# A change to a kernel

A Trainium2 kernel in raw Bass. Each change is traced through the code before it is run; then its result is given, and at the end why.

## The inputs

From the reference program:

~~~python
D_MODEL = 1024
BATCH = 1
SEQ = 512
DEPTH = 2
RW_HEADS = 8
RW_HEAD_DIM = 64
RW_WIDTH = RW_HEADS * RW_HEAD_DIM
RW_DECAY_RANK = 64
RW_ICLR_RANK = 64
RW_GATE_RANK = 128
RW_COLS = 3 * RW_WIDTH + RW_DECAY_RANK + RW_ICLR_RANK + RW_GATE_RANK
RW_GN_EPS = 64e-5
RET_HEADS = 4
RET_QK_DIM = 64
RET_V_DIM = 128
RET_QK_WIDTH = RET_HEADS * RET_QK_DIM
RET_V_WIDTH = RET_HEADS * RET_V_DIM
RET_COLS = 2 * RET_QK_WIDTH + 2 * RET_V_WIDTH
RET_CHUNK = 128
ROPE_BASE = 10000.0
SG_GROUPS = 4
SG_CHUNK = 128
SG_WIDTH = 512
SG_GROUP_DIM = SG_WIDTH // SG_GROUPS
SG_COLS = 2 * SG_WIDTH
N_BRANCH = 3
BRANCH_WIDTH = 512
GATE_COLS = N_BRANCH * D_MODEL
IN_COLS = RW_COLS + RET_COLS + SG_COLS + GATE_COLS
D_FF = 2816
CONV_WIDTH = 3
EPS = 1e-6
DEPTH_2 = 1
MEM_LEN = 256
HEAD_DIM = 64
CONV_CH = D_MODEL // 4
ATTN_HEADS = (3 * D_MODEL // 4) // HEAD_DIM
ATTN_WIDTH = ATTN_HEADS * HEAD_DIM
MIX_WIDTH = CONV_CH + ATTN_WIDTH
IN_WIDTH = 2 * CONV_CH + 3 * ATTN_WIDTH
MEM_HEADS = 4
def setup_inputs(seed=0):
    out = dict(first_inputs(seed))
    for name, value in second_inputs(seed + 1).items():
        if name != "x":
            out[name + "_2"] = value
    return out
def setup_inputs(seed=0):
    import zlib
    import numpy as np
    out = dict(_drawn_inputs(seed))
    spreads = {}
    factors = {'rw_w_up': 8.0,
     'rw_a0': 2.961,
     'rw_k_k': 3.79,
     'rw_k_a': 2.928,
     'rw_lnx_g': 2.936,
     'sg_ln_g': 3.261,
     'sg_ln_b': 5.347,
     'conv_ln_g_2': 3.464,
     'conv_ln_b_2': 4.935,
     'conv_out_g_2': 4.209,
     'xattn_norm_g_2': 8.0,
     'mem_norm_g_2': 8.0,
     'b_group_2': 26.408,
     'b_router_2': 58.08,
     'final_norm_g_2': 7.918,
     'moe_norm_g_2': 8.0}
    for name, (base, spread) in spreads.items():
        noise = np.random.default_rng([zlib.crc32(name.encode()), seed]).standard_normal(out[name].shape)
        drawn = base * np.exp(spread * noise) if base else spread * noise
        out[name] = __import__('jax').numpy.asarray(drawn.astype(out[name].dtype))
    for name, factor in factors.items():
        out[name] = (out[name] * factor).astype(out[name].dtype)
    return out
~~~

## The kernel

This version passes the check below. Parts that the changes do not touch are left out, as marked.

~~~python
from contextlib import ExitStack
import numpy as np
import concourse.bass as bass
from concourse import mybir
F32 = mybir.dt.float32
F32R = mybir.dt.float32r
ALU = mybir.AluOpType
ACT = mybir.ActivationFunctionType
AX = mybir.AxisListType
P = 128
D = 1024
S = 512
KD = D // P
DEPTH = 2
# ... lines 15 to 23 left out
DECAY = float(np.exp(-0.5))
# ... lines 25 to 32 left out
MEM_LEN = 256
# ... lines 34 to 40 left out
LCOLS = {}
# ... lines 42 to 47 left out
GCOLS = {}
# ... lines 49 to 51 left out
    GCOLS[_name] = (_n, _n + _k)
# ... lines 53 to 91 left out
def sem_set(nc, ctx, prefix, names):
    named, every = {}, []
    for n in names.split():
        n, _, k = n.partition("*")
        made = [ctx.enter_context(nc.semaphore(f"{prefix}_{n}{i if k else ''}")) for i in range(int(k or 1))]
# ... lines 97 to 102 left out
    act.activation(out, out, ACT.Exp, scale=-0.5).then_inc(sem, 1)
# ... lines 104 to 111 left out
class FrontWork:
    def __init__(self, nc, T, homes):
        def at(home, skip, name, *shape, dt=F32):
            return over(nc, home + skip * 1024, "front_" + name, *shape, dt=dt)
# ... lines 116 to 118 left out
        scaled = at(runs, 0, "scaled_a", 4, S), at(beta, 0, "scaled_b", 4, S)
        self.early_lo = lambda k: early_lo[k // 4][:, k % 4, :]
        self.scaled = lambda k: scaled[k // 4][:, k % 4, :]
# ... lines 122 to 142 left out
def front_phase(nc, T, f, stale, weights, layer, R, homes, y_ret, y_sg, back, W, rec, Q):
# ... lines 144 to 146 left out
    B = FrontWork(nc, T, homes)
# ... lines 148 to 152 left out
    with ExitStack() as ctx:
        def part(name, *shape, dt=F32):
            return ctx.enter_context(nc.sbuf_tensor(f"front_{name}_{layer}", [P, *shape], dt))
# ... lines 156 to 222 left out
                nc.gpsimd.tensor_tensor(v[:, m, :], v[:, m, :], B.rows[:, 0, :], ALU.mult).then_inc(f["scaled"], 1)
# ... lines 224 to 385 left out
        def _(act):
# ... lines 387 to 459 left out
            def grow(j):
                act.wait_ge(f["scanned"], j + 1)
                nc.scalar.activation(R.runs[:, j, :, 1:C + 1], by_chunk(B.w[:, j, :]), ACT.Exp,
                                     scale=-DECAY).then_inc(f["run_ready"], 1)
# ... lines 464 to 885 left out
        n, part = chunk_part(slot)
# ... lines 887 to 912 left out
        n, part = chunk_part(slot)
# ... lines 914 to 959 left out
        n, part = chunk_part(slot)
# ... lines 961 to 996 left out
REC_SEMS = ("operands_ready product turned turned_taken t1_done t1_taken lt_ready bt_ready masked x_ready xt_begun xt_ready "
            "step_done zeroed right_begun change_begun right_done right_taken y_begun u_done u_taken y_part change_done "
# ... lines 999 to 1005 stand in the diff
def back_chunk(n):
    if n < OUTS:
# ... lines 1008 to 1010 left out
    if n < DOWNS:
        return 16 + (n - UPS) // 2
    return 38 + (n - DOWNS) // 3
# ... lines 1014 to 1023 left out
def merge_fetch(T, sync, f, layer, i):
    o = i % 2 * 12 * P
    sync.dma_start(T.w[:, 1, o:o + 12 * P],
                   pick(T.dram["w_merge"], layer, KD * BACK_ORDER[i // KD] + i % KD)).then_inc(f["m_full"][i % 2], 16)
# ... lines 1028 to 1034 left out
def back_fetch(T, sems, layer):
    def fetch(sync, c):
        s, full = c % 2, sems["w_full"][c % 2]
        if c < 16:
            for t in range(2):
                sync.dma_start(T.w[:, s, t * KD * P:(t + 1) * KD * P],
                               pick(T.dram["w_out"], layer, 2 * (c - 12) + t)).then_inc(full, 16)
        elif c < 38:
            sync.dma_start(T.w[:, s, 0:KD * 256], pick(T.dram["ffn_up"], layer, c - 16)).then_inc(full, 16)
        else:
            sync.dma_start(T.w[:, s, 0:FT * P], pick(T.dram["ffn_down"], layer, c - 38)).then_inc(full, 16)
# ... lines 1046 to 1048 left out
class BackWork:
    def __init__(self, nc, T, home):
        def at(skip, name, *shape, dt=F32):
            return over(nc, home + int(skip * 1024), "back_" + name, *shape, dt=dt)
# ... lines 1053 to 1059 left out
        self.m_hi, self.sig = at(0, "m_hi", KD, S, dt=F32R), at(102, "sig", 2, S)
        self.made_hi, self.made_lo = at(0, "made_hi", FT, S, dt=F32R), at(44, "made_lo", FT, S, dt=F32R)
        self.sq_sum, self.x_rstd = at(102, "sq_sum", S), at(104, "x_rstd", S)
# ... lines 1063 to 1074 stand in the diff
        if n < OUTS:
            return merge_raw(T, n)
        c = back_chunk(n)
# ... lines 1078 to 1081 left out
        if n < DOWNS:
            t = (n - UPS) % 2
            return T.w[:, s, 0:KD * 256].rearrange("p (k c) -> p k c", k=KD)[:, :, t * P:t * P + P]
        k, nk = DOWN_PARTS[(n - DOWNS) % 3]
# ... lines 1086 to 1092 left out
    with nc.Block() as block:
        @block.sync
        def _(sync):
            clear(sync, stale)
            clear(sync, nxt)
            for i in range(2, 24):
                sync.wait_ge(f["w_lo"], 2 * i - 2)
                merge_fetch(T, sync, f, layer, i)
                if i == 12:
                    sync.wait_ge(q["y_taken"], NCH)
                    sync.dma_start(B.up[:, :], R.up()[:, 1, :]).then_inc(f["loaded"], 16)
                    sync.dma_start(xT[:, :, :], T.spilled if layer else T.dram["xT"]).then_inc(f["x_full"], 16)
                    fetch(sync, OUT_FIRST)
            for c in range(OUT_FIRST + 1, BACK_CHUNKS):
                sync.wait_ge(f["w_lo"], BACK_LAST[max(c - 2, OUT_FIRST - 1)] + 1)
                fetch(sync, c)
                if c == 13:
                    sync.wait_ge(f["out_done"], PAIRS)
                    clear(sync, q)
                    sync.dma_start(B.taps[:, :, :], T.dram["ffn_conv"][ds(layer, 1)].rearrange(
                        "l p j c -> p (l j) c")).then_inc(f["taps_loaded"], 16)
                    sync.dma_start(T.ng2[:, :], pick(T.dram["next_gains"], layer + 1)).then_inc(nxt["gains"], 16)
                if c == 20:
                    sync.wait_ge(f["u_hi"], KD)
                    sync.wait_ge(f["u_lo"], KD)
                    next_cols(T, sync, layer + 1)
            for s in range(2):
                sync.wait_ge(f["w_lo"], BACK_LAST[BACK_CHUNKS - 2 + s] + 1)
                next_fetch(T, sync, layer + 1, s)
        @block.gpsimd
        def _(pool):
# ... lines 1124 to 1129 left out
            for i in range(24):
                *early, last, end = tile_slots(i)
                for slot in early:
                    beneath(slot)
                low(2 * i + 2)
# ... lines 1135 to 1142 stand in the diff
        @block.tensor
        def _(pe):
# ... lines 1145 to 1221 left out
            def sum_squares(x, first):
                nc.tensor.matmul(T.ps[6][:, :], T.ones[:, :], x, start=first, stop=not first).then_inc(f["x_summed"], 1)
# ... lines 1224 to 1246 left out
            def up_first():
                pe.wait_ge(f["w_hi"], UPS + 1)
                for k in range(KD):
                    pe.wait_ge(f["u_hi"], k + 1)
# ... lines 1251 to 1254 left out
                for k in range(KD):
                    pe.wait_ge(f["u_lo"], k + 1)
# ... lines 1257 to 1259 left out
            def up_tile(j, t):
                n = UPS + 2 * j + t
                if t == 0 and j >= 2:
                    pe.wait_ge(f["made"], j - 1)
                pe.wait_ge(f["w_hi"], n + 1)
                passes(n, T.ps[2 * (j % 2) + t][:, :], *h_tiles, every, True, True).then_inc(f["done"], 1)
            def down_part(m, part):
# ... lines 1267 to 1270 left out
                if m == 0:
                    pe.wait_ge(f["made"], first_k + nk)
# ... lines 1273 to 1275 left out
            def sum_next(m):
# ... lines 1277 to 1279 left out
                else:
                    pe.wait_ge(f["x_squared"], KD + m + 1)
                    x = B.next_sq[:, m % 2, :]
                nc.tensor.matmul(T.ps[6][:, :], T.ones[:, :], x, start=(m == KD - 2),
                                 stop=(m == KD - 1)).then_inc(f["x_summed"], 1)
# ... lines 1285 to 1297 left out
            pe.wait_ge(f["x_squared"], KD)
# ... lines 1299 to 1311 left out
        def _(act):
# ... lines 1313 to 1323 left out
            def squares():
                for j in range(PAIRS):
                    act.wait_ge(f["centred"], j + 1)
                    nc.scalar.activation(B.sq[:, j, :], y_rw[:, j, :], ACT.Square).then_inc(f["squared"], 1)
            def logs():
                for j in range(PAIRS):
                    act.wait_ge(f["var_done"], j + 1)
                    nc.scalar.activation(B.rstd[:, j, :], T.ps[4 + j][:, :], ACT.Ln, bias=T.eps(GN_EPS),
                                         scale=1.0 / 64).then_inc(f["rooted"], 1)
            def roots():
                for j in range(PAIRS):
                    act.wait_ge(f["rooted"], j + 1)
                    nc.scalar.activation(B.rstd[:, j, :], B.rstd[:, j, :], ACT.Exp, scale=-0.5).then_inc(f["rooted"], 1)
# ... lines 1337 to 1339 left out
            def square_x(m, n):
                act.wait_ge(f["x_added"], n + 1)
                if m >= 2:
                    act.wait_ge(f["sq_added"], (KD - 2) * (n > m) + max(1, m - 2))
                elif n > m:
# ... lines 1345 to 1350 stand in the diff
                    f["u_hi"], 1)
            for i in range(24):
                slots = iter(tile_slots(i))
# ... lines 1354 to 1371 left out
                if i == 4:
                    act.wait_ge(f["sg_gated"], 2)
# ... lines 1374 to 1387 left out
            act.wait_ge(f["x_summed"], 2)
            rsqrt(act, f["norm_rooted"], 0, B.x_rstd[:, :], T.ps[6][:, :], 1.0 / D, T.eps(EPS))
            act.wait_ge(f["taps_loaded"], 16)
            for j in range(FT):
                s = j % 2
                for t in range(2):
                    act.wait_ge(f["done"], UPS + 2 * j + t + 1)
                    high(UPS + 2 * j + t + 2)
                    if t == 0 and j >= 2:
                        act.wait_ge(f["made"], j - 1)
                    act.wait_ge(f["scaled"], 2 * j + t + 1)
                    nc.scalar.activation(B.conv[:, 2 * s + t, :], B.un[:, 2 * s + t, :], ACT.Identity,
                                         bias=B.taps[:, j, 4 * t + 3:4 * t + 4],
                                         scale=B.taps[:, j, 4 * t + 2:4 * t + 3]).then_inc(
                                             (f["gate_taken"], f["val_taken"])[t], 1)
                act.wait_ge(f["conv_done"], j + 1)
                nc.scalar.activation(B.conv[:, 2 * s, :], B.conv[:, 2 * s, :], ACT.Silu).then_inc(f["silu_done"], 1)
            for m in range(KD):
                for part in range(3):
                    act.wait_ge(f["done"], DOWNS + 3 * m + part + 1)
                    high(DOWNS + 3 * m + part + 2)
# ... lines 1409 to 1411 left out
                if m == 0:
                    act.wait_ge(f["gains_made"], 1)
# ... lines 1414 to 1419 stand in the diff
            def low_y(part, before):
                for k in range(4):
# ... lines 1422 to 1439 left out
            def finish_front(slot):
                if slot == 4:
                    nc.vector.tensor_tensor(R.bonus[:, 3, :], R.bonus[:, 3, :], R.p[:, 11, :], ALU.mult)
                if slot in (14, 19):
                    group = (14, 19).index(slot)
                    mixed, taken = late[group]
                    nc.vector.tensor_tensor(y_sg[:, 2 + group, :], mixed, taken, ALU.mult).then_inc(f["sg_gated"], 1)
# ... lines 1447 to 1463 left out
            def add_x(m, cols):
                nc.vector.tensor_tensor(xT[:, m, cols], xT[:, m, cols], T.ps[4 + m % 2][:, cols], ALU.add).then_inc(
                    f["x_added"], 1)
            def add_square(m, n):
                dve.wait_ge(f["x_squared"], n + 1)
# ... lines 1469 to 1473 left out
            def convolve(j):
                s = j % 2
                for t in range(2):
                    c, u = B.conv[:, 2 * s + t, :], B.un[:, 2 * s + t, :]
                    dve.wait_ge(f["done"], UPS + 2 * j + t + 1)
                    nc.vector.tensor_tensor(u, T.ps[2 * s + t][:, :], B.x_rstd[:, :], ALU.mult).then_inc(f["scaled"], 1)
                    tap = lambda e: B.taps[:, j, 4 * t + e:4 * t + e + 1]
                    dve.wait_ge(f["scaled"], 2 * j + t + 1)
                    dve.wait_ge((f["gate_taken"], f["val_taken"])[t], j + 1)
# ... lines 1483 to 1486 left out
                    if t == 0:
                        st.then_inc(f["conv_done"], 1)
                    else:
                        link(st)
                dve.wait_ge(f["silu_done"], j + 1)
# ... lines 1492 to 1494 left out
                nc.vector.tensor_tensor(lo, product, hi.bitcast(F32), ALU.subtract).then_inc(f["made"], 1)
# ... lines 1496 to 1520 left out
            for m in range(KD):
                dve.wait_ge(f["done"], OUTS + m + 1)
                add_x(m, every)
                dve.wait_ge(f["u_hi"], m + 1)
                nc.vector.scalar_tensor_tensor(out=h_lo[:, m, :], in0=xT[:, m, :], scalar=gain[:, m:m + 1],
                                               in1=h_hi[:, m, :].bitcast(F32), op0=ALU.mult,
                                               op1=ALU.subtract).then_inc(f["u_lo"], 1)
# ... lines 1528 to 1530 left out
            dve.wait_ge(f["taps_loaded"], 16)
# ... lines 1532 to 1534 left out
            nc.vector.tensor_tensor(T.ng[:, :], T.ng2[:, 0:KD], T.ng2[:, KD:2 * KD], ALU.mult).then_inc(
                f["gains_made"], 1)
            dve.wait_ge(f["gains_made"], 1)
            for m in range(KD):
                dve.wait_ge(f["done"], DOWNS + 3 * m + 3)
                add_x(m, every)
                dve.wait_ge(f["z_hi"], m + 1)
                nc.vector.scalar_tensor_tensor(out=h_lo[:, m, :], in0=xT[:, m, :], scalar=T.ng[:, m:m + 1],
                                               in1=h_hi[:, m, :].bitcast(F32), op0=ALU.mult,
# ... lines 1544 to 1549 stand in the diff
        sync.dma_start(out[first:first + 32], x[other:other + 32]).then_inc(sem, 16)
def pick(dram, *index):
    ap = dram
# ... lines 1553 to 1555 left out
def next_home(nc):
    return -(-nc.sbuf_base // 32) * 32
def over(nc, home, name, *shape, dt=F32):
    return nc.alloc_sbuf_tensor_at(f"{name}_{nc.next_id()}", [P, *shape], dt, offset=home).ap()
def shared(nc, ctx, dram):
    def sb(name, *shape):
        return ctx.enter_context(nc.sbuf_tensor(name, [P, *shape], F32))
    T = Named()
    T.dram = dram
    T.xT = sb("xT", KD, S)
    T.hT_home = next_home(nc)
    T.hT = sb("hT", KD, S)
    T.w_home = next_home(nc)
    T.w = sb("w", 2, 12 * 256)
    T.ident, T.head_ones, T.ones = sb("ident", P), sb("head_ones", P), sb("ones", P)
    T.lc, T.scalars, T.g2 = sb("layer_cols", NLCOL), sb("scalars", 4), sb("gains2", NGCOL)
    T.ng = sb("next_gain", KD)
    T.eps = lambda e: T.scalars[:, (EPS, GN_EPS, LN_EPS).index(e):][:, 0:1]
    T.half_17ln2 = T.scalars[:, 3:4]
    T.ps = [ctx.enter_context(nc.psum_tensor(f"bank{i}", [P, 512], F32)) for i in range(8)]
    return T
def pick4(dram, i):
    return dram[ds(i, 1)].rearrange("l p a c -> p (l a) c")
def resident_parts(nc, ctx, T):
    T.h_hi = over(nc, T.hT_home, "h_hi", KD, S, dt=F32R)
    T.h_lo = ctx.enter_context(nc.sbuf_tensor(f"h_lo_{nc.next_id()}", [P, KD, S], F32R))
    T.ng2 = over(nc, next_home(nc) + 133 * 1024, "next_gains", 2 * KD)
    T.next_hi_home = next_home(nc) + 114 * 1024
    T.next_hi = over(nc, T.next_hi_home, "next_hi", 2, KD, P, dt=F32R)
    T.w_lo = over(nc, T.next_hi_home + 8 * 1024, "w_lo", 2, KD, P, dt=F32R)
def shared_sems(nc, ctx):
    return {name: sem_set(nc, ctx, name, names) for name, names in (
        ("stored", "done scaled"), ("next", "w_full*2 cols gains w_hi"))}
START_SEMS = "x_full*8 loaded ones_ready gains_made z_hi z_lo squared_act squared_pool"
def start_phase(nc, T, sems):
    with nc.sbuf_tensor([P, KD, S], F32) as sq, nc.Block() as block:
        @block.sync
        def _(sync):
            sync.dma_start(T.ng2[:, :], pick(T.dram["next_gains"], 0)).then_inc(T.sems["next"]["gains"], 16)
            for k in range(KD):
                sync.dma_start(T.xT[:, k, :], T.dram["xT"][:, k, :]).then_inc(sems["x_full"][k], 16)
            next_cols(T, sync, 0)
            loads = [(T.scalars[:, :], T.dram["scalars"]), (T.ident[:, :], T.dram["ident4"][:, 0:P]),
                     (T.head_ones[:, :], T.dram["head_ones"]), (T.g2[:, :], T.dram["gains2"])]
# ... lines 1600 to 1605 left out
        def _(pool):
            nc.gpsimd.memset(T.ones[:, :], 1.0).then_inc(sems["ones_ready"], 1)
            for k in range(1, KD, 2):
                pool.wait_ge(sems["x_full"][k], 16)
                nc.gpsimd.tensor_tensor(sq[:, k, :], T.xT[:, k, :], T.xT[:, k, :], ALU.mult).then_inc(
# ... lines 1611 to 1614 left out
        def _(act):
            act.wait_ge(sems["gains_made"], 1)
            for k in range(KD):
                act.wait_ge(sems["x_full"][k], 16)
                nc.scalar.activation(T.h_hi[:, k, :], T.xT[:, k, :], ACT.Identity, scale=T.ng[:, k:k + 1]).then_inc(
                    sems["z_hi"], 1)
                if k % 2 == 0:
                    nc.scalar.activation(sq[:, k, :], T.xT[:, k, :], ACT.Square).then_inc(sems["squared_act"], 1)
# ... lines 1623 to 1625 left out
        def _(pe):
# ... lines 1627 to 1630 left out
            next_products(nc, T, pe, sems["z_hi"], sems["z_lo"])
        @block.vector
        def _(dve):
            dve.wait_ge(T.sems["next"]["gains"], 16)
            nc.vector.tensor_tensor(T.ng[:, :], T.ng2[:, 0:KD], T.ng2[:, KD:2 * KD], ALU.mult).then_inc(
                sems["gains_made"], 1)
            dve.wait_ge(sems["gains_made"], 1)
            for k in range(KD):
                dve.wait_ge(sems["z_hi"], k + 1)
                nc.vector.scalar_tensor_tensor(out=T.h_lo[:, k, :], in0=T.xT[:, k, :], scalar=T.ng[:, k:k + 1],
                                               in1=T.h_hi[:, k, :].bitcast(F32), op0=ALU.mult,
                                               op1=ALU.subtract).then_inc(sems["z_lo"], 1)
# ... lines 1643 to 1645 left out
def layers(nc, ctx, T):
# ... lines 1647 to 1649 left out
    T.spilled = nc.dram_tensor("spilled", (P, KD, S), F32).ap()
    d = T.dram
    start_phase(nc, T, start)
    for layer in range(DEPTH):
        gain = lambda name: T.lc[:, LCOLS[name][0]:LCOLS[name][1]]
        w_in = lambda c: pick(d["w_in"], layer, c)
        with ExitStack() as rw:
            homes = []
            def keep(name, *shape):
                homes.append(next_home(nc))
                return rw.enter_context(nc.sbuf_tensor(f"{name}_{layer}", [P, *shape], F32))
# ... lines 1661 to 1665 left out
            rw.enter_context(nc.sbuf_tensor(f"rw_gap_{layer}", [P, S - PAIRS * NCH], F32))
# ... lines 1667 to 1672 left out
            with nc.sbuf_tensor(f"front_spare_{layer}", [P, 28 * 256], F32):
                late = front_phase(nc, T, front, stale, w_in, layer, R, (*homes[1:8], rest), y_ret, y_sg, back, W, rec, Q)
            with nc.sbuf_tensor(f"back_rest_{layer}", [P, 47 * 256], F32):
                back_phase(nc, T, back, rec, front, layer, R, y_ret, y_sg, W, Q, late, gain("norm2_g"))
    T.after_layers = back
# ... lines 1678 to 1685 left out
ATT_STEPS = tuple(range(8, 22)) + (23, 24, 25, 26, 28, 29, 30, 31, 33, 34)
ATT_VALUES = tuple(ATT_STEPS[4 * g] for g in range(1, ATT_PAIRS)) + (35,)
# ... lines 1688 to 1696 stand in the diff
            "conv_squared conv_total out_rooted conv_normed conv_hi conv_lo "
            "x_added zx_hi zx_lo zx_squared zx_added zx_summed cross_rooted cross_turned cross_scaled "
# ... lines 1699 to 1701 left out
class MidWork:
    def __init__(self, nc, T, home):
        def at(skip, name, *shape, dt=F32):
            return over(nc, home + int(skip * 1024), "mid_" + name, *shape, dt=dt)
# ... lines 1706 to 1712 left out
        self.mem_k, self.a, self.mem_v = at(97, "mem_k", KD, MEM_LEN), at(105, "a", 3, S), at(111, "mem_v", 2, D)
        self.mem_hi = at(119, "mem_hi", KD, MEM_LEN, dt=F32R)
        self.r, self.r1, self.sq = at(127, "r", S), at(129, "r1", S), at(131, "sq", S)
        self.rm = self.r1[:, 0:MEM_LEN]
        self.r_col, self.rm_col = at(133, "r_col", 4), at(133.03125, "rm_col", 2)
# ... lines 1718 to 1724 stand in the diff
        self.x_sq_out = lambda k: (self.sq, self.a_sum)[k % 2][:, :]
        self.q, self.x_pT, self.x_sc = at(72, "q", KD, S), at(16, "x_pT", 2, 2, S), at(88, "x_sc", 2, 4, MEM_LEN)
class Routing:
    def __init__(self, nc, T, home):
        E, G = N_EXPERTS, N_GROUPS
        top = [home]
        def at(skip, name, *shape, dt=F32):
            return over(nc, home + int(skip * 1024), "moe_" + name, *shape, dt=dt)
        def then(name, *shape, dt=F32):
            made = over(nc, top[0], "moe_" + name, *shape, dt=dt)
            top[0] += -(-4 * int(np.prod(shape)) // 32) * 32
            return made
# ... lines 1737 to 1743 left out
        self.before, self.slots = then("before", P), then("slots", SLOTS)
# ... lines 1745 to 1754 left out
        self.m0, self.m1, self.m2, self.t1, self.t2, self.g1, self.g2 = (
            then(n, 4, 1) for n in "m0 m1 m2 t1 t2 g1 g2".split())
# ... lines 1757 to 1767 left out
def mid_phase(nc, T, f, stale, home, M, moe):
    B = MidWork(nc, T, home)
# ... lines 1770 to 1772 left out
    xT, half = T.xT, KD // 2
    z_hi, z_lo = T.h_hi, T.h_lo
    gain = lambda name, k: T.g2[:, GCOLS[name][0] + k:GCOLS[name][0] + k + 1]
# ... lines 1776 to 1790 left out
    def mem_lo(k):
# ... lines 1792 to 1796 left out
        return divmod(ATT_STEPS.index(n), 4) if n in ATT_STEPS else (None, None)
# ... lines 1798 to 1801 left out
    with nc.Block() as block:
        @block.sync
        def _(sync):
# ... lines 1805 to 1808 left out
            sync.dma_start(B.inv[:, :], T.dram["rope_inv"]).then_inc(f["tables_loaded"], 16)
# ... lines 1810 to 1835 left out
        def _(pool):
# ... lines 1837 to 1852 left out
                pool.wait_ge(f["swapped"][i % 2], 64 * (i // 2 + 1))
                nc.gpsimd.tensor_tensor(pair(n), pair(n), B.table[:, 0, :], ALU.mult).then_inc(f["cos_done"], 1)
            def add_squares(g):
# ... lines 1856 to 1865 stand in the diff
                    add_squares(summed_pair(n))
                if n > CROSS_OUT:
                    add_tile(n - CROSS_OUT - 1)
        @block.tensor
        def _(pe):
# ... lines 1871 to 1880 left out
            def feature_job(n, hi, lo, width=S, hook=None, late_hook=None):
# ... lines 1882 to 1887 left out
                for k in todo:
                    if n == MEM_K and k == 0:
                        pe.wait_ge(f["mem_hi"], KD)
# ... lines 1891 to 1893 left out
                for k in todo:
                    if n == MEM_K and k == 0:
                        pe.wait_ge(f["mem_lo"], KD)
# ... lines 1897 to 1937 left out
            def out_job(n):
# ... lines 1939 to 1942 left out
                if n == OUT_2:
# ... lines 1944 to 1946 left out
                    pe.wait_ge(f["conv_hi"], 2)
                    pe.wait_ge(f["conv_lo"], 2)
                    pe.wait_ge(f["swung_act"], 4 * ATT_PAIRS)
# ... lines 1950 to 1959 stand in the diff
                    mm = nc.tensor.matmul(T.ps[5][:, m:m + 1], B.r[0:1, m * P:m * P + P], T.ones[0:1, 0:1],
# ... lines 1961 to 1971 stand in the diff
                for m in range(2):
                    mm = nc.tensor.matmul(T.ps[5][:, m:m + 1], B.rm[0:1, m * P:m * P + P], T.ones[0:1, 0:1],
                                          start=(m == 0), stop=(m == 1), skip_group_check=True)
                mm.then_inc(f["mem_turned"], 1)
            def scores(g, s):
                if s == 0:
# ... lines 1978 to 1980 left out
                    if g == 0:
                        pe.wait_ge(f["mem_taken"], 1)
# ... lines 1983 to 2017 left out
            def sum_conv():
                pe.wait_ge(f["conv_done"], 1)
# ... lines 2020 to 2028 left out
            def sum_a():
                pe.wait_ge(f["a_added"], ATT_PAIRS - 1)
                pe.wait_ge(f["out_rooted"], 1)
                nc.tensor.matmul(T.ps[7][:, :], T.ones[:, :], B.a_sum[:, :], start=True, stop=True).then_inc(
# ... lines 2033 to 2083 left out
            def cross_hook(n):
# ... lines 2085 to 2090 left out
                    cross_scores(h)
                    if h:
                        cross_values(h - 1)
# ... lines 2094 to 2101 stand in the diff
                    sum_mem()
                if n == 7:
                    turn_mem()
# ... lines 2105 to 2226 left out
        def _(act):
# ... lines 2228 to 2235 left out
            def root(sem, before, out, sums, scale, eps):
                rsqrt(nc.scalar, f[sem], before, out, sums, scale, T.eps(eps))
            def take(n):
# ... lines 2239 to 2244 left out
                elif n in V_JOBS:
# ... lines 2246 to 2248 left out
                    for m in range(4):
                        ins = nc.scalar.activation(B.v[:, m, 256 * x:256 * x + 256],
                                                   T.ps[m // 2][:, (m % 2) * 256:(m % 2) * 256 + 256], ACT.Identity,
                                                   scale=B.r_col[:, m:m + 1])
                        if m % 2:
                            ins.then_inc(f["took"][m // 2], 1)
                elif MEM_V <= n < OUT_2 and t == 1:
                    x = (n - MEM_V) // 2
                    for m in range(2):
                        nc.scalar.activation(B.mem_v[:, m, 256 * x:256 * x + 256], T.ps[m][:, 0:256], ACT.Identity,
# ... lines 2259 to 2269 stand in the diff
                    nc.scalar.activation(B.mem_hi[:, k, :], B.mem[:, k, :], ACT.Identity,
                                         scale=gain("mem_norm_g_2", k)).then_inc(f["mem_hi"], 1)
                for k in range(KD):
                    nc.scalar.activation(B.mem_sq[:, k, :], B.mem[:, k, :], ACT.Square).then_inc(f["mem_squared"], 1)
            def exps(g, s):
                for u in range(2):
                    act.wait_ge(f["maxed"], 4 * g + 2 * s + u + 1)
                    for m in (2 * s, 2 * s + 1):
                        x, i = B.sc[:, u, m, :], 4 * u + m
                        nc.scalar.activation(x, x, ACT.Exp, bias=B.st[:, g % 2, 1, i:i + 1], scale=HEAD_DIM ** -0.5,
                                             accum_out=B.st[:, g % 2, 2, i:i + 1]).then_inc(f["exped"], 1)
            def normalise(g, s):
                act.wait_ge(f["inverted"], 2 * g + s + 1)
                for m in (2 * s, 2 * s + 1):
                    x = B.sc[:, 1, m, :]
                    nc.scalar.activation(x, x, ACT.Identity, scale=B.st[:, g % 2, 2, 4 + m:5 + m]).then_inc(
# ... lines 2286 to 2290 left out
            def put(g):
# ... lines 2292 to 2294 left out
                else:
                    nc.scalar.activation(T.h_hi[:, 2 + g, :], T.ps[6][:, :], ACT.Identity,
                                         scale=gain("attn_out_g_2", g)).then_inc(f["a_hi"], 1)
# ... lines 2298 to 2300 left out
                nc.scalar.activation(square[:, :], T.ps[6][:, :], ACT.Square).then_inc(f["a_squared"], 1)
            def early_a():
                for g in range(3):
                    nc.scalar.activation(T.h_hi[:, 2 + g, :], B.a[:, g, :], ACT.Identity,
                                         scale=gain("attn_out_g_2", g)).then_inc(f["a_hi"], 1)
# ... lines 2306 to 2319 left out
            def weigh_tile(k):
                act.wait_ge(f["took"][k % 2], (CROSS_OUT + k) // 2 + 1)
                if k < last:
# ... lines 2323 to 2325 left out
                    nc.scalar.activation(M.xg[:, k % 2, :], xT[:, k, :], ACT.Identity,
                                         scale=gain("moe_norm_g_2", k)).then_inc(f["xg_ready"], 1)
                if k >= 2:
                    act.wait_ge(f["sq_added"], k - 1)
                nc.scalar.activation(M.sq[:, k % 2, :], xT[:, k, :], ACT.Square).then_inc(f["sq_ready"], 1)
            def high_tile(k):
# ... lines 2332 to 2339 stand in the diff
                if frees_both:
                    take(n)
                high(n + 2)
# ... lines 2343 to 2350 stand in the diff
                if n == 2:
                    act.wait_ge(f["angles"], 1)
# ... lines 2353 to 2364 left out
                if n == 6:
                    act.wait_ge(f["mem_summed"], 1)
                    act.wait_ge(f["x_scaled"], KD)
                    root("mem_rooted", 0, B.rm, T.ps[4][:, 0:MEM_LEN], 1.0 / D, EPS)
                if n == 7:
                    act.wait_ge(f["mem_turned"], 1)
                    nc.scalar.copy(B.rm_col[:, :], T.ps[5][:, 0:2]).then_inc(f["mem_taken"], 1)
# ... lines 2372 to 2384 left out
                if n == 28:
# ... lines 2386 to 2389 left out
                    for t in range(2):
                        nc.scalar.activation(act_gate[:, t, :], acc[:, t, :], ACT.Square).then_inc(f["conv_squared"], 1)
# ... lines 2392 to 2401 left out
                if OUT_2 <= n < CROSS:
                    k = n - OUT_2
                    act.wait_ge(f["x_added"], k + 1)
                    nc.scalar.activation(B.zx_hi[:, k, :], xT[:, k, :], ACT.Identity,
                                         scale=gain("xattn_norm_g_2", k)).then_inc(f["zx_hi"], 1)
                    if k >= 2:
                        act.wait_ge(f["zx_added"], max(1, k - 2))
                    nc.scalar.activation(B.x_sq_out(k), xT[:, k, :], ACT.Square).then_inc(f["zx_squared"], 1)
# ... lines 2410 to 2412 left out
                if n == CROSS + 1:
                    act.wait_ge(f["cross_turned"], 1)
                    for e, scale in enumerate((1 / 16, -1 / 16)):
                        nc.scalar.mul(B.rxs[:, e, :], T.ps[6][:, 0:4], scale).then_inc(f["cross_scaled"], 1)
# ... lines 2417 to 2440 left out
        def _(dve):
            link = Chain(dve, f["clock"])
            def make_tables():
                ang, turns = B.ang, B.turns
                dve.wait_ge(f["tables_loaded"], 32)
                link(nc.vector.tensor_copy(ang[:, :], B.pos[:, :]))
                link(nc.vector.tensor_scalar(ang[:, :], ang[:, :], B.inv[:, 0:1], None, ALU.mult))
                for e, shift in enumerate((np.pi / 2, 0.0)):
                    r = B.table[:, e, :]
                    link(nc.vector.tensor_scalar(turns[:, :], ang[:, :], float(shift), float(1 / (2 * np.pi)), ALU.add,
                                                 ALU.mult))
                    link(nc.vector.tensor_scalar(turns[:, :], turns[:, :], 12582912.0, None, ALU.add))
                    link(nc.vector.tensor_scalar(turns[:, :], turns[:, :], -12582912.0, None, ALU.add))
                    link(nc.vector.scalar_tensor_tensor(out=r, in0=turns[:, :], scalar=-TWO_PI[0], in1=ang[:, :],
                                                        op0=ALU.mult, op1=ALU.add))
                    for part in TWO_PI[1:]:
                        link(nc.vector.scalar_tensor_tensor(out=r, in0=turns[:, :], scalar=-part, in1=r, op0=ALU.mult,
                                                            op1=ALU.add))
                    link(nc.vector.tensor_scalar(r, r, float(shift), None, ALU.add))
# ... lines 2460 to 2466 stand in the diff
                dve.wait_ge(f["both_rooted"], 2)
                nc.vector.tensor_tensor(B.r[:, :], B.r[:, :], B.r1[:, :], ALU.mult).then_inc(f["r_ready"], 1)
            def scale_x():
                for k in range(KD):
                    nc.vector.scalar_tensor_tensor(out=xT[:, k, :], in0=xT[:, k, :], scalar=gain("final_g", k),
                                                   in1=B.r1[:, :], op0=ALU.mult, op1=ALU.mult).then_inc(
                                                       f["x_scaled"], 1)
            def scale_tables():
                dve.wait_ge(f["tables"], 2)
                dve.wait_ge(f["r_ready"], 1)
                link(nc.vector.tensor_tensor(B.table[:, 0, :], B.table[:, 0, :], B.r[:, :], ALU.mult))
                link(nc.vector.scalar_tensor_tensor(out=B.table[:, 1, :], in0=B.table[:, 1, :],
                                                    scalar=B.inv[:, 1:2], in1=B.r[:, :], op0=ALU.mult,
                                                    op1=ALU.mult))
                dve.sem_inc(f["scaled_tables"], 1)
            def low_mem():
                for k in range(KD):
                    dve.wait_ge(f["mem_hi"], k + 1)
                    nc.vector.scalar_tensor_tensor(out=mem_lo(k), in0=B.mem[:, k, :], scalar=gain("mem_norm_g_2", k),
                                                   in1=B.mem_hi[:, k, :].bitcast(F32), op0=ALU.mult,
                                                   op1=ALU.subtract).then_inc(f["mem_lo"], 1)
# ... lines 2488 to 2729 left out
                    dve.sem_inc(f["conv_done"], 1)
# ... lines 2731 to 2769 left out
def experts_phase(nc, T, sems, stale, M, quads, first_quad, first=False):
# ... lines 2771 to 2775 left out
    with nc.Block() as block:
# ... lines 2777 to 2885 left out
                pe.wait_ge(sems["x_squared"], k + 1)
                nc.tensor.matmul(y_banks[0][:, :], T.ones[:, :], M.out_sq[:, k % 4, :], start=(k == 0),
                                 stop=(k == KD - 1)).then_inc(sems["x_summed"], 1)
# ... lines 2889 to 2901 left out
                pe.wait_ge(sems["made"], g + 1)
# ... lines 2903 to 2960 left out
        def _(act):
# ... lines 2962 to 2967 left out
            def silu(g, s, b):
                act.wait_ge(sems["up_done"], g + 2)
                nc.scalar.activation(sil[:, :], up_banks[0][:, :], ACT.Silu,
                                     scale=slot_gate[:, s, 2 * b + 1:2 * b + 2]).then_inc(sems["silu_done"], 1)
# ... lines 2972 to 2982 left out
            for q, s, more in quads_and_more(act):
                for b in range(2):
# ... lines 2985 to 2993 left out
                    for half in range(2):
# ... lines 2995 to 2997 left out
                        nc.scalar.activation(y_hi[:, 512 * half:512 * half + 512], y_banks[half][:, :], ACT.Identity,
                                             scale=slot_gate[:, s, 2 * b:2 * b + 1]).then_inc(sems["y_hi"], 1)
# ... lines 3000 to 3008 left out
                                act.wait_ge(sems["x_summed"], k - 3)
                            nc.scalar.activation(M.out_sq[:, k % 4, :], T.xT[:, k, :], ACT.Square).then_inc(
                                sems["x_squared"], 1)
                        act.wait_ge(sems["x_summed"], KD)
                        rsqrt(act, sems["out_rooted"], 0, M.out_root[:, :], y_banks[0][:, :], 1.0 / D, T.eps(EPS))
        @block.vector
        def _(dve):
# ... lines 3016 to 3019 left out
                dve.wait_ge(sems["silu_done"], g + 1)
                nc.vector.scalar_tensor_tensor(out=mid[:, :], in0=up_banks[1][:, :],
                                               scalar=slot_gate[:, s, 2 * b + 1:2 * b + 2], in1=sil[:, :],
                                               op0=ALU.mult, op1=ALU.mult).then_inc(sems["made"], 1)
# ... lines 3024 to 3062 left out
            for q, s, more in quads_and_more(dve):
                for b in range(2):
# ... lines 3065 to 3068 left out
                    final = b == 1 and not more
# ... lines 3070 to 3104 left out
                                               in1=root[:, :], op0=ALU.mult, op1=ALU.mult).then_inc(sems["scaled"], 1)
# ... lines 3106 to 3108 left out
                sync.wait_ge(sems["scaled"], k + 1)
# ... lines 3110 to 3113 left out
def block_two(nc, T, out):
    stored = T.sems["stored"]
    gain = lambda name: T.g2[:, GCOLS[name][0]:GCOLS[name][1]]
    with ExitStack() as ctx:
        mid, moe = sem_set(nc, ctx, "mid", MID_SEMS), sem_set(nc, ctx, "moe", MOE_SEMS)
        home = next_home(nc)
        ctx.enter_context(nc.sbuf_tensor("mid_rest", [P, 134 * 256 - 64], F32))
# ... lines 3121 to 3139 left out
        T = shared(nc, ctx, dram)
        T.sems = shared_sems(nc, ctx)
# ... lines 3142 to 3173 left out
def ret_tables():
    f4 = np.float32
    inv = 1.0 / (f4(10000.0) ** np.linspace(0.0, 1.0, 32, dtype=f4))
# ... lines 3177 to 3184 left out
def layout(a):
# ... lines 3186 to 3229 left out
    inv = 1.0 / (np.float32(10000.0) ** (np.arange(32, dtype=np.float32) * np.float32(2.0 / 64)))
# ... lines 3231 to 3256 left out
~~~

## The check

Each version is built for the chip and then run in the instruction-level simulator with its race detector on. The run must end, and the outputs must be finite and agree with the reference within bounds. A version can fail by a data race, a semaphore race, a deadlock, NaN or inf, wrong values, a read of memory that it has not written, or a refusal by the build. The simulator fills memory that was never written with NaN and refuses most reads of bytes that still belong to an earlier tile.

## Change 1, to the kernel above

~~~diff
--- before.py
+++ after.py
@@ -999,7 +999,7 @@
             "changed state_ready y_done y_taken clock")
 BACK_SEMS = ("m_full*2 x_full w_full*2 w_hi w_lo done clock loaded mean_done centred squared var_done rooted gate_done out_done "
              "y_hi y_lo sig_done added m_hi m_lo x_added x_squared sq_added x_summed norm_rooted "
-             "sg_gated u_hi u_lo scaled taps_loaded gate_taken val_taken conv_done silu_done made gains_made z_hi z_lo")
+             "sg_gated u_hi u_lo scaled taps_loaded gate_taken val_taken conv_done silu_done made gains_made z_hi z_lo gain_squared gain_added")
 BACK_ORDER = (1, 2, 0)
 GATES, OUTS, UPS, DOWNS, BACK_JOBS = 0, 48, 56, 100, 124
 DOWN_PARTS = ((0, 8), (8, 8), (16, FT - 16))
@@ -1063,12 +1063,14 @@
         self.un, self.x_sq = at(106, "un", 4, S), at(106, "x_sq", 2, S)
         self.conv, self.taps = at(88, "conv", 4, S), at(132, "taps", FT, 8)
         self.next_sq = at(106, "next_sq", 2, S)
+        self.gain_sq, self.gain_sum = at(110, "gain_sq", 2, S), at(98, "gain_sum", S)
 def back_phase(nc, T, f, q, stale, layer, R, y_ret, y_sg, B, Q, late, gain):
     xT, h_hi, h_lo = T.xT, T.h_hi, T.h_lo
     RET, SG, RW = range(3)
     col = lambda name, j: T.lc[:, LCOLS[name][0] + j:LCOLS[name][0] + j + 1]
     fetch = back_fetch(T, f, layer)
     nxt = T.sems["next"]
+    final = layer == DEPTH - 1
     y_rw = R.y
     y = y_ret, y_sg, y_rw
     def raw(n):
@@ -1135,8 +1137,17 @@
                 beneath(last)
                 low(2 * i + 3)
                 beneath(end)
+            def add_gain_square(m):
+                pool.wait_ge(f["gain_squared"], m + 1)
+                if m > 1:
+                    pool.wait_ge(f["gain_added"], m - 1)
+                nc.gpsimd.tensor_tensor(B.gain_sum, B.gain_sq[:, 0, :] if m == 1 else B.gain_sum, B.gain_sq[:, m % 2, :],
+                                        ALU.add).then_inc(f["gain_added"], 1)
             for n in range(OUTS + 2, BACK_JOBS):
                 low(n)
+                m, part = divmod(n - DOWNS, 3)
+                if final and m >= 2 and part == 1:
+                    add_gain_square(m - 1)
             for t in range(2):
                 pool.wait_ge(f["done"], BACK_JOBS - 1 + t)
                 next_low(nc, T, pool, t)
@@ -1345,6 +1356,12 @@
                     act.wait_ge(f["x_summed"], 2)
                 square = B.next_sq if n > m else B.x_sq
                 nc.scalar.activation(square[:, m % 2, :], xT[:, m, :], ACT.Square).then_inc(f["x_squared"], 1)
+            def square_gain(m):
+                if m >= 2:
+                    act.wait_ge(f["gain_added"], max(1, m - 2))
+                nc.scalar.activation(B.gain_sq[:, m % 2, :], xT[:, m, :], ACT.Square,
+                                     scale=T.g2[:, GCOLS["final_g"][0] + m:GCOLS["final_g"][0] + m + 1]).then_inc(
+                                         f["gain_squared"], 1)
             def high_u(m):
                 act.wait_ge(f["x_added"], m + 1)
                 nc.scalar.activation(h_hi[:, m, :], xT[:, m, :], ACT.Identity, scale=gain[:, m:m + 1]).then_inc(
@@ -1414,6 +1431,8 @@
                 nc.scalar.activation(h_hi[:, m, :], xT[:, m, :], ACT.Identity, scale=T.ng[:, m:m + 1]).then_inc(
                     f["z_hi"], 1)
                 square_x(m, KD + m)
+                if final:
+                    square_gain(m)
         @block.vector
         def _(dve):
             link = Chain(dve, f["clock"])
@@ -1544,6 +1563,10 @@
                                                op1=ALU.subtract).then_inc(f["z_lo"], 1)
                 if 1 <= m <= KD - 2:
                     add_square(m, KD + m)
+            if final:
+                dve.wait_ge(f["gain_squared"], KD)
+                dve.wait_ge(f["gain_added"], KD - 2)
+                nc.vector.tensor_tensor(B.gain_sum, B.gain_sum, B.gain_sq[:, (KD - 1) % 2, :], ALU.add)
 def swap_halves(sync, out, x, sem):
     for first in range(0, P, 32):
         other = first ^ 32
@@ -1688,9 +1711,9 @@
 TAPS_FIRST, TAPS_STEPS = 6, 15
 BAND = 3 * P + S
 MID_SEMS = ("w_full*2 w_hi w_lo done took*2 tables_loaded band_loaded conv_loaded mem_loaded clock "
-            "x_squared x_summed first_rooted both_summed both_rooted r_ready x_scaled "
+            "x_summed first_rooted both_summed both_rooted r_ready x_scaled "
             "angles tables scaled_tables swapped*2 half_rotated cos_done rotated r_turned r_taken "
-            "mem_hi mem_lo mem_squared mem_summed mem_rooted mem_turned mem_taken "
+            "mem_hi mem_lo mem_squared mem_sq_added mem_summed mem_rooted mem_turned mem_taken "
             "scored masked maxed exped normed_act inverted normed swung swung_act swung_dve summed "
             "a_kept a_squared a_added a_total a_rooted a_hi a_lo early_lo "
             "gate_scaled gate_sig tapped conv_done conv_summed centred var_summed conv_rooted conv_scaled conv_silu "
@@ -1718,7 +1741,7 @@
         self.st, self.rxs = at(133.125, "st", 2, 3, 8), at(133.3125, "rxs", 2, 4)
         self.mem_lo = [over(nc, T.w_home + (12 * s + KD) * 1024, "mid_mem_lo", 4, MEM_LEN, dt=F32R) for s in (0, 1)]
         self.pos, self.ang = at(40, "pos", S, dt=mybir.dt.int32), at(42, "ang", S)
-        self.turns, self.x_sq, self.inv = at(44, "turns", S), at(46, "x_sq", 4, S), at(54, "inv", 2)
+        self.turns, self.gain_sum, self.inv = at(44, "turns", S), at(98, "gain_sum", S), at(54, "inv", 2)
         self.mem, self.mem_sq = at(56, "mem", KD, MEM_LEN), at(64, "mem_sq", KD, MEM_LEN)
         self.zx_hi, self.zx_lo = at(40, "zx_hi", KD, S, dt=F32R), at(56, "zx_lo", KD, S, dt=F32R)
         self.zx_sum = self.table[:, 0, :]
@@ -1856,10 +1879,19 @@
                 pool.wait_ge(f["a_squared"], g + 1)
                 nc.gpsimd.tensor_tensor(B.a_sum[:, :], B.a_sum[:, :], B.sq[:, :], ALU.add).then_inc(f["a_added"], 1)
                 pool.wait_ge(f["a_added"], g)
+            def add_mem_square(k):
+                pool.wait_ge(f["mem_squared"], k + 1)
+                if k > 1:
+                    pool.wait_ge(f["mem_sq_added"], k - 1)
+                nc.gpsimd.tensor_tensor(B.mem_sq[:, 0, :], B.mem_sq[:, 0, :], B.mem_sq[:, k, :], ALU.add).then_inc(
+                    f["mem_sq_added"], 1)
             pool.sem_inc(f["w_lo"], 2)
             for n in range(MID_JOBS):
                 if 2 <= n + 1 < MID_JOBS:
                     low(n + 1)
+                if n in (3, 4, 5):
+                    for k in range(*((1, 4), (4, 6), (6, KD))[n - 3]):
+                        add_mem_square(k)
                 if n - 1 in TURNED:
                     times_cos(n - 1)
                 if summed_pair(n):
@@ -1950,10 +1982,9 @@
                     pe.wait_ge(f["swung_dve"], 4 * ATT_PAIRS)
                 columns(n, T.ps[t][:, :], hi, lo, range(2, KD), True, True)
                 columns(n, T.ps[2 + t][:, :], hi, lo, range(2), True, True).then_inc(f["done"], 1)
-            def sum_x(k):
-                pe.wait_ge(f["x_squared"], k + 1)
-                nc.tensor.matmul(T.ps[3][:, :], T.ones[:, :], B.x_sq[:, k % 4, :], start=(k == 0),
-                                 stop=(k == KD - 1)).then_inc(f["x_summed"], 1)
+            def sum_x():
+                nc.tensor.matmul(T.ps[3][:, :], T.ones[:, :], B.gain_sum, start=True, stop=True).then_inc(
+                    f["x_summed"], 1)
             def turn_r():
                 pe.wait_ge(f["r_ready"], 1)
                 for m in range(4):
@@ -1961,11 +1992,9 @@
                                           start=(m == 0), stop=(m == 3), skip_group_check=True)
                 mm.then_inc(f["r_turned"], 1)
             def sum_mem():
-                for k in range(KD):
-                    pe.wait_ge(f["mem_squared"], k + 1)
-                    mm = nc.tensor.matmul(T.ps[4][:, 0:MEM_LEN], T.ones[:, :], B.mem_sq[:, k, :], start=(k == 0),
-                                          stop=(k == KD - 1))
-                mm.then_inc(f["mem_summed"], 1)
+                pe.wait_ge(f["mem_sq_added"], KD - 1)
+                nc.tensor.matmul(T.ps[4][:, 0:MEM_LEN], T.ones[:, :], B.mem_sq[:, 0, :], start=True,
+                                 stop=True).then_inc(f["mem_summed"], 1)
             def turn_mem():
                 pe.wait_ge(f["mem_rooted"], 2)
                 pe.wait_ge(f["r_taken"], 1)
@@ -2094,8 +2123,7 @@
                 return both
             def between(n):
                 if n == 1:
-                    for k in range(KD):
-                        sum_x(k)
+                    sum_x()
                 if n == 5:
                     turn_r()
                 if n == 6:
@@ -2259,11 +2287,6 @@
                                              scale=B.rm_col[:, m:m + 1]).then_inc(f["took"][m], 1)
                 elif CROSS <= n < CROSS_OUT:
                     nc.scalar.copy(B.q[:, n - CROSS, :], bank[:, :]).then_inc(f["took"][t], 1)
-            def square_x(k):
-                if k >= 4:
-                    act.wait_ge(f["x_summed"], k - 3)
-                nc.scalar.activation(B.x_sq[:, k % 4, :], xT[:, k, :], ACT.Square, scale=gain("final_g", k)).then_inc(
-                    f["x_squared"], 1)
             def split_mem():
                 act.wait_ge(f["mem_loaded"], 16)
                 for k in range(KD):
@@ -2332,8 +2355,6 @@
                 act.wait_ge(f["tile_turned"], k + 1)
                 nc.scalar.copy(M.tile(M.h_hi, k), T.ps[2 + k % 3][:, :].rearrange("p (m c) -> p m c", m=4)).then_inc(
                     f["tile_hi"], 1)
-            square_x(0)
-            square_x(1)
             for n in range(MID_JOBS):
                 act.wait_ge(f["done"], n + 1)
                 frees_both = n in V_JOBS or (MEM_V <= n < OUT_2 and n % 2 == 1)
@@ -2343,8 +2364,6 @@
                 if not frees_both:
                     take(n)
                 if n == 1:
-                    for k in range(2, KD):
-                        square_x(k)
                     root("first_rooted", 0, B.r1[:, :], T.ps[6][:, :], 1.0 / D, EPS)
                     act.wait_ge(f["both_summed"], 1)
                     root("both_rooted", 0, B.r[:, :], B.r[:, :], 1.0 / D, EPS)
@@ -2460,7 +2479,7 @@
                     link(nc.vector.tensor_scalar(r, r, 3.1415925, -3.1415925, ALU.min, ALU.max))
                 dve.sem_inc(f["angles"], 1)
             def combine_roots():
-                dve.wait_ge(f["x_summed"], KD)
+                dve.wait_ge(f["x_summed"], 1)
                 dve.wait_ge(f["first_rooted"], 2)
                 link(nc.vector.tensor_tensor(B.r[:, :], T.ps[3][:, :], B.r1[:, :], ALU.mult))
                 nc.vector.tensor_tensor(B.r[:, :], B.r[:, :], B.r1[:, :], ALU.mult).then_inc(f["both_summed"], 1)
~~~

### Trace

1. Hunks in order.
- BACK_SEMS: adds `gain_squared`, `gain_added`.
- BackWork: `gain_sq` at 110 KiB (2 slots of 2 KiB, 110 to 114), `gain_sum` at 98 KiB (98 to 100).
- `final` is true for layer 1.
- Pool: `add_gain_square(m)` sums `gain_sq` slots into `gain_sum`, called in the `low(n)` loop.
- Act: `square_gain(m)` writes `gain_sq[:, m % 2]` from `xT[:, m]`, scale from `T.g2`.
- Act: call after `square_x(m, KD + m)`.
- DVE: last add of slot 1 into `gain_sum`, no increment.
- MID_SEMS: drops `x_squared`, adds `mem_sq_added`.
- MidWork: `x_sq` dropped, `gain_sum` at 98.
- Pool: `add_mem_square(k)`, k = 1..7, at n = 3, 4, 5.
- PE: `sum_x` becomes one matmul into `T.ps[3]`, no wait.
- PE: `sum_mem` becomes one matmul into `T.ps[4]`.
- `between(1)`: one `sum_x()`.
- Act: mid `square_x` and its calls removed (three hunks).
- DVE: `x_summed` wait goes from 8 to 1.

2. Pool schedule in the back phase. DOWNS = 100, BACK_JOBS = 124. For n < 100, `divmod` gives negative m, so there is no call. Calls need m >= 2 and part == 1: n = 107, 110, 113, 116, 119, 122, giving `add_gain_square(1)` to `(6)`. That is six increments, so `gain_added` ends at 6 = KD - 2, the value the DVE waits for. `gain_squared` ends at 8 = KD. The counts agree.

3. What each pool add reads.
- add(1): waits `gain_squared >= 2`, reads slots 0 and 1, writes `gain_sum`, `gain_added` becomes 1.
- add(2): waits `gain_squared >= 3` and `gain_added >= 1`, reads slot 0, becomes 2.
- add(3): reads slot 1, becomes 3.
- add(4): slot 0, 4. add(5): slot 1, 5. add(6): slot 0, 6.
- DVE: waits 8 and 6, reads slot 1 (square 7).
The reads after writes are all closed by these waits. In general add(k) has completed once `gain_added >= k`.

4. Reuse of the slots by Act. `square_gain(m)` overwrites slot m % 2, last read by add(m - 2) (add(1) for m = 2 and m = 3). Its wait is `act.wait_ge(f["gain_added"], max(1, m - 2))`.
- m = 2: slot 0, reader add(1), needs 1, waits 1.
- m = 3: slot 1, reader add(1), needs 1, waits 1.
- m = 4: slot 0, reader add(2), needs 2, waits 2.
- m = 7: slot 1, reader add(5), needs 5, waits 5.
Each overwrite is ordered after its reader. Each semaphore has one incrementing engine.

5. Deadlock between Act, Pool and PE? add(k) sits after `low(103 + 3k + 1)`, that is n = 107 for k = 1. It needs `square_gain(1)`, at the end of Act trip m = 1. That trip waits for `done >= 100 + 3 + 3 = 106` (jobs up to 105) and `x_added` from the DVE `add_x(1)`, which waits on the same `done`. Those jobs need `low(n)` for n <= 105, issued before the add. In the other direction `square_gain(2)` needs add(1), which needs `low(107)`. `low` is left out; Act issues `high(107)` in trip m = 1 (`DOWNS + 3 + 2 + 2`), before that point. Last: add(6) after `low(122)` needs `square_gain(6)`, jobs up to 120, and `gain_added >= 4`. `high(122)` is issued in trip 6. `low(123)` follows add(6), and job 123 is not needed before trip 7. No cycle forms.

6. Do 110 to 114 KiB hold live data? `un` spans 106 to 114, so `gain_sq` lies over `un[:, 2]` and `un[:, 3]`, used for s = 1. With FT = 22 (UPS 56 to DOWNS 100, two per j) the last j is 21, s = 1. Readers are Act's Identity and the DVE taps in `convolve(21)`. `square_gain(0)` follows `square_x(0, 8)`, which waits `x_added >= 9`. That increment comes from the DVE `add_x(0)`, behind `done >= 103`. The PE wait `made >= first_k + nk` for m == 0 reaches 22 at part 2, so all of `convolve` and the Act reads before `silu_done` are complete. `next_sq` takes 106 to 110 and `next_hi` starts at 114; both abut without overlap. Act then writes both slots under the name `gain_sq` before any read.

7. Do 98 to 100 KiB? `made_lo` is 44 + 22·2 = 88, `conv` 88 to 96, `sq_sum` 102 to 104, `x_rstd` 104 to 106. No printed buffer covers 98 to 100; lines 1053 to 1059 are left out. add(1) writes `gain_sum` without reading it first.

8. `xT[:, m]` read by `square_gain(m)`: the wait `x_added >= KD + m + 1` in `square_x` precedes it on the Act queue. `T.g2` was loaded in the start phase. The pointer scale is the same column the removed `gain("final_g", k)` named, so the summand is unchanged.

9. Hand-over to the mid phase. `sum_x` reads the mid `gain_sum` with no wait, and the DVE add has no increment. The two lie in different `nc.Block()` scopes, and the removed mid `square_x(0)` read `xT` with no wait across that same boundary. What closes it is the block end, whose lines are not printed. Is the address the same? The mid `home` is `next_home(nc)` after the `rw` stack has closed. `T.next_hi_home` is `next_home + 114 KiB` and `ng2` is at 133, which fits the back offsets (`gain_sq` ending at 114, `taps` at 132), pointing to the same base. The line building `W` is left out.

10. Overlap in the mid phase. `mem_k` at 97 has 8·256·4 = 8 KiB, 97 to 105, and covers `gain_sum`. It is filled by takes of the MEM_K jobs, which wait `mem_hi >= KD`. `sum_x` is issued at `between(1)`; the `done` increments of later matmuls follow it, since the Trainium skill, "PSUM — Partial Sum Buffer", states that matmuls start and complete in program order. The take is thus ordered after the read. The job number MEM_K is not printed.

11. Name of the bytes. The back phase writes them through the tensor `back_gain_sum`, the mid phase reads through a new tensor `mid_gain_sum`, never written under that name, after `back_rest` closed and `mid_rest` was allocated over the range. Is that refused as a read of an earlier tile's bytes? These are `alloc_sbuf_tensor_at` aliases. The data handed across phases elsewhere (`T.h_hi`, `T.next_hi`, `late`) keeps one object for write and read. `T.h_hi` over `T.hT` is a printed alias, but no printed line reads `hT` after a write through `h_hi`. Here the first access under the name `mid_gain_sum` is a read of bytes last written by another tensor, which matches the read the check refuses.

12. Memory squares. k runs 1..3, 4..5, 6..7: seven increments, and `sum_mem` waits KD - 1 = 7. Each add waits `mem_squared >= k + 1` and the previous add. The place of `split_mem` in the Act loop is left out; if it came after Act's n = 3 trip, `low(5)` stuck behind the add could block `done`. The old `sum_mem` at n = 6 bounds it only loosely.

13. Removed waits. `x_squared` tied `sum_x` to Act's n = 1 trip, after `done >= 2`; `T.ps[3]` now is written right after job 1. Earlier users of that bank in the mid phase are not printed. `scale_x` overwrites `xT`, which Act no longer reads there, so that loss is harmless. `x_summed` ends at 1, as waited.

14. Weighing. Semaphore counts, slot reuse and the waits cycle close in steps 2 to 8. The finding of step 11 does not depend on the schedule and comes at `between(1)`, ahead of the open point in step 12. The forecast is that the run stops at `sum_x` on a read of bytes belonging to an earlier tile.

Verdict before the run: it reads memory that it has not written, or goes out of bounds (chance of passing: 36 in 100).

### Result

The version read memory that it had not written, or went out of bounds.

~~~text
RuntimeError: Attempt to read data for sbuf tensor mid_gain_sum_19603_19604 (id: 268) accessed memory that's potentially conflicting with
  - back_gain_sum_9853_9854 (line 1582, 
~~~

## Trying a fix

Step 11 found this fault: `mid_gain_sum_19603_19604` (id: 268) is read by `sum_x()`, while its bytes belong to `back_gain_sum_9853_9854`; the cut line number 1582 goes with the latter. The mid phase must read the back phase's own object, which `T` can carry.

~~~diff
--- before.py
+++ after.py
@@ -1065,4 +1065,5 @@
         self.next_sq = at(106, "next_sq", 2, S)
         self.gain_sq, self.gain_sum = at(110, "gain_sq", 2, S), at(98, "gain_sum", S)
+        T.gain_sum = self.gain_sum
 def back_phase(nc, T, f, q, stale, layer, R, y_ret, y_sg, B, Q, late, gain):
     xT, h_hi, h_lo = T.xT, T.h_hi, T.h_lo
@@ -1742,5 +1743,5 @@
         self.mem_lo = [over(nc, T.w_home + (12 * s + KD) * 1024, "mid_mem_lo", 4, MEM_LEN, dt=F32R) for s in (0, 1)]
         self.pos, self.ang = at(40, "pos", S, dt=mybir.dt.int32), at(42, "ang", S)
-        self.turns, self.gain_sum, self.inv = at(44, "turns", S), at(98, "gain_sum", S), at(54, "inv", 2)
+        self.turns, self.gain_sum, self.inv = at(44, "turns", S), T.gain_sum, at(54, "inv", 2)
         self.mem, self.mem_sq = at(56, "mem", KD, MEM_LEN), at(64, "mem_sq", KD, MEM_LEN)
         self.zx_hi, self.zx_lo = at(40, "zx_hi", KD, S, dt=F32R), at(56, "zx_lo", KD, S, dt=F32R)
~~~

Writer and reader now share one tensor, as they do for `T.next_hi`, and no space or semaphore count changes. The last `BackWork` built is likely the one layer 1 uses, so `T.gain_sum` holds its sum. What remains are points the first fault hid: the place of `split_mem` against the Pool adds, an earlier use of `T.ps[3]`, and a left-out mid buffer over 98 to 100 KiB. These weigh less than the closed fault. Chance of passing: 79 in 100.

The patched version passed the check.

The pass confirms step 11: with one object for write and read, the matmul in `sum_x()` is accepted. The doubts the forecast lists did not fail in the simulator; it was not run on a chip. The choice of the last `BackWork` rests on left-out lines. If both homes are equal, as is likely, the patch only quiets the check: instructions and addresses stay the same. It gives up nothing of the change; `resident_parts` could hold the tensor too.

## Why change 1 failed

The rule comes from the check: most reads of bytes that still belong to an earlier tensor are refused, and `over` makes a new tensor at each call, whatever its offset. Before the change the mid `square_x` wrote `B.x_sq` and the old `sum_x` read that same tensor, inside one phase.

Likely only the checker objects: the base that builds `W` is not printed, but equal homes would give the matmul the intended sums.

The trace in hindsight. Step 11 decided it, by the right cause. Step 13 overstates one removed wait: the old `sum_x(0)` waited only for `x_squared >= 1`, which `square_x(0)` gave ahead of Act's job loop, so only the calls for k = 2 to 7 were tied to Act's n = 1 trip, and the old first write of `T.ps[3]` did not wait for that trip. Steps 5, 7, 9, 10, 12 and 13 rested partly on left-out lines (`low`, the base of `W`, MEM_K, the place of `split_mem`, earlier users of `T.ps[3]`). The message settles step 9's address doubt as far as overlap goes. The patched version keeps every wait unchanged, so the unwaited `sum_x` across the block end, the possible stall at `add_mem_square` and the `T.ps[3]` doubt do not fail in the simulator.

To carry over. When a change moves a computation into an earlier phase and passes the result on in SBUF, check that the later read goes through the same tensor object that was written. A fresh `over(...)` at the same offset is a new tensor, and the check refuses most reads through it until those bytes are written through it.
